# A change to a kernel

A Trainium2 kernel in Tile. Each change is traced through the code before it is run; then its result is given, and at the end why.

## The inputs

From the reference program:

~~~python
D_MODEL = 1024
BATCH = 1
SEQ = 1024
DEPTH = 2
GRID_W = 64
CTX_LEN = 256
N_ATT_HEADS = 4
ATT_HEAD_DIM = 64
ATT_V_DIM = 2 * ATT_HEAD_DIM
QK_WIDTH = N_ATT_HEADS * 2 * ATT_HEAD_DIM
ATT_WIDTH = N_ATT_HEADS * ATT_V_DIM
CONV_WIDTH = D_MODEL // 4
CONV_WIDTH_K = 3
FOURIER_WIDTH = D_MODEL // 4
FOURIER_GROUPS = 4
FOURIER_GROUP_DIM = FOURIER_WIDTH // FOURIER_GROUPS
MIX_WIDTH = ATT_WIDTH + CONV_WIDTH + FOURIER_WIDTH
IN_WIDTH = 2 * QK_WIDTH + ATT_WIDTH + 3 * CONV_WIDTH + FOURIER_WIDTH
SPLITS = (QK_WIDTH, 2 * QK_WIDTH, 2 * QK_WIDTH + ATT_WIDTH,
          2 * QK_WIDTH + ATT_WIDTH + CONV_WIDTH,
          2 * QK_WIDTH + ATT_WIDTH + 2 * CONV_WIDTH,
          2 * QK_WIDTH + ATT_WIDTH + 3 * CONV_WIDTH)
D_FF = 4 * D_MODEL
Q_BLOCK = 128
ROPE_BASE = 10000.0
LN_EPS = 1e-5
RMS_EPS = 1e-5
DEEPNORM_ALPHA = (2 * DEPTH) ** 0.25
DEEPNORM_BETA = (8 * DEPTH) ** -0.25
kernel_name = "hymba_diffattn_conv_fnet_deepnorm_trunk"
def setup_inputs(seed: int = 0) -> dict:
    key = jax.random.key(seed)
    ks = jax.random.split(key, 20)
    f32 = jnp.float32
    D = D_MODEL
    x = jax.random.normal(ks[0], (BATCH, SEQ, D), f32)
    c = jax.random.normal(ks[1], (BATCH, D), f32)
    ctx = jax.random.normal(ks[2], (BATCH, CTX_LEN, D), f32)
    c_ctx = jax.random.normal(ks[3], (D,), f32)
    w_mod = jax.random.normal(ks[4], (DEPTH, D, 6 * D), f32) * D ** -0.5
    b_mod = jax.random.normal(ks[5], (DEPTH, 6 * D), f32) * 0.02
    col_scale = jnp.ones((IN_WIDTH,), f32).at[2 * QK_WIDTH:2 * QK_WIDTH + ATT_WIDTH].set(DEEPNORM_BETA)
    w_in = jax.random.normal(ks[6], (DEPTH, D, IN_WIDTH), f32) * D ** -0.5 * col_scale
    diff_lambda = jax.random.normal(ks[7], (DEPTH, 4, ATT_HEAD_DIM), f32) * 0.1
    subln_w = 1.0 + 0.02 * jax.random.normal(ks[8], (DEPTH, ATT_V_DIM), f32)
    conv_w = jax.random.normal(ks[9], (DEPTH, CONV_WIDTH_K, CONV_WIDTH), f32) * CONV_WIDTH_K ** -0.5
    conv_b = jax.random.normal(ks[10], (DEPTH, CONV_WIDTH), f32) * 0.02
    w_out = jax.random.normal(ks[11], (DEPTH, MIX_WIDTH, D), f32) * MIX_WIDTH ** -0.5 * DEEPNORM_BETA
    ln1_g = 1.0 + 0.02 * jax.random.normal(ks[12], (DEPTH, D), f32)
    ln1_b = 0.02 * jax.random.normal(ks[13], (DEPTH, D), f32)
    w_up = jax.random.normal(ks[14], (DEPTH, D, D_FF), f32) * D ** -0.5 * DEEPNORM_BETA
    w_down = jax.random.normal(ks[15], (DEPTH, D_FF, D), f32) * D_FF ** -0.5 * DEEPNORM_BETA
    ln2_g = 1.0 + 0.02 * jax.random.normal(ks[16], (DEPTH, D), f32)
    ln2_b = 0.02 * jax.random.normal(ks[17], (DEPTH, D), f32)
    return {"x": x, "c": c, "ctx": ctx, "c_ctx": c_ctx, "w_mod": w_mod, "b_mod": b_mod,
            "w_in": w_in, "diff_lambda": diff_lambda, "subln_w": subln_w, "conv_w": conv_w,
            "conv_b": conv_b, "w_out": w_out, "ln1_g": ln1_g, "ln1_b": ln1_b, "w_up": w_up,
            "w_down": w_down, "ln2_g": ln2_g, "ln2_b": ln2_b}
def setup_inputs(seed=0):
    import zlib
    import numpy as np
    out = dict(_drawn_inputs(seed))
    spreads = {}
    factors = {'b_mod': 2.808, 'diff_lambda': 3.539, 'subln_w': 8.0, 'conv_b': 8.0}
    for name, (base, spread) in spreads.items():
        noise = np.random.default_rng([zlib.crc32(name.encode()), seed]).standard_normal(out[name].shape)
        drawn = base * np.exp(spread * noise) if base else spread * noise
        out[name] = __import__('jax').numpy.asarray(drawn.astype(out[name].dtype))
    for name, factor in factors.items():
        out[name] = (out[name] * factor).astype(out[name].dtype)
    return out
~~~

## The kernel

This version passes the check below. Parts that the changes do not touch are left out, as marked.

~~~python
import math
import numpy as np
import concourse.bacc as bacc
import concourse.bass as bass
import concourse.tile as tile
from concourse import mybir
from concourse.bass_utils import run_bass_kernel_spmd
F32 = mybir.dt.float32
F32R = mybir.dt.float32r
AF = mybir.ActivationFunctionType
ALU = mybir.AluOpType
AX = mybir.AxisListType
# ... lines 13 to 15 left out
SEQ = 1024
CTX = 256
TOK = SEQ + CTX
DEPTH = 2
NH = 4
FF = 4096
KT = D // 128
NFF = FF // 128
ALPHA = (2 * DEPTH) ** 0.25
# ... lines 25 to 30 left out
ORDER = ["k0 u0 u1 F k2 q0 c0 g0 k1 v0 c1 q1 q2 g1 q3 k3 v1", "k0 q0 v0 F u0 c0 g0 k1 q1 u1 c1 g1 k2 q2 k3 q3 v1"]
WQ = 2
BG = 4
DB = (1, 4, 5, 6, 7, 8)
UO = (0, 1, 1, 2, 3, 4, 4, 5)
UE = (0, 0, 1, 2, 3, 3, 4, 5)
RY = 1
PRE = 4
BGD = 1
PREK = 5
BGS = 3
FT = 0
# ... lines 43 to 48 stand in the diff
WOE = 1
WO = ((0, 0), (0, 1), (2, 0), (2, 1), (4, 0), (4, 1), (6, 0), (6, 1))
MANA = None
LAG = 3
HLOAD = (4, 1)
VLOAD = (2, 0)
SLICES = (3, 5, 8)
SQ = 'scalar'
def host_layout(a):
# ... lines 58 to 61 left out
    o["xT"] = xa.T.reshape(KT, 128, TOK)
# ... lines 63 to 80 left out
    o["lnr"] = ln
    o["lnc"] = ln.reshape(2, 4, KT, 128).transpose(3, 0, 1, 2)
    o["sub"] = a["subln_w"].T
    o["dl"] = a["diff_lambda"].reshape(1, 512)
    return {k: np.ascontiguousarray(v) for k, v in o.items()}
def const_arrays():
# ... lines 87 to 91 left out
    t = np.arange(SEQ)
# ... lines 93 to 112 left out
def chunks(n):
    out = []
    c = 0
    while c < n:
        out.append((c, min(512, n - c)))
        c += 512
    return out
class Prog:
    def __init__(self, nc, tc, a, out, pools):
        self.nc, self.tc, self.a, self.out = nc, tc, a, out
        self.cp, self.sp, self.pp, self.dp = pools
# ... lines 124 to 131 left out
    def nm(self, s):
        self.n += 1
        return f"{s}_{self.n}"
    def s5(self, dt=F32, shape=(128, 1280)):
        return self.sp.tile(list(shape), dt, tag="s5", bufs=self.N5, name=self.nm("a"))
    def s4(self, dt=F32, shape=(128, 1024)):
        return self.sp.tile(list(shape), dt, tag="s4", bufs=self.N4, name=self.nm("b"))
# ... lines 139 to 144 left out
    def p3(self):
        t = self.pp.tile([128, 3, 512], F32, tag="p3", bufs=2, name=self.nm("p"))
        return t.rearrange("p a b -> p (a b)")
    def p1(self):
        return self.pp.tile([128, 512], F32, tag="p1", bufs=2, name=self.nm("q"))
# ... lines 150 to 152 left out
    def load(self, dst, src):
        if dst.dtype == F32R:
            dst = dst.bitcast(F32)
        self.last_load = self.nc.sync.dma_start(dst, src).ins
# ... lines 157 to 160 left out
    def lo(self, out, x, hi, eng=None):
        (eng or self.nc.vector).tensor_tensor(out, x, hi, op=ALU.subtract)
    def mm3(self, out, lh, ll, rh, rl, start, stop):
        mm = self.nc.tensor.matmul
        mm(out, lh, rh, start=start, stop=False)
        mm(out, lh, rl, start=False, stop=False)
        mm(out, ll, rh, start=False, stop=stop)
    def wq_push(self, src, shape, los=None):
        self.wsrc.append((src, shape, los))
    def wq_fill(self, depth, eng=None):
        while self.wsrc and len(self.wrdy) < depth:
            src, shape, los = self.wsrc.pop(0)
            self.wrdy.append(self.wblock(src, shape, eng, los))
    def wget(self):
        self.wq_fill(1)
        return self.wrdy.pop(0)
    def run_bg(self, n):
        while n > 0 and self.bg:
            try:
                n -= next(self.bg[0])
            except StopIteration:
                self.bg.pop(0)
    def flush_bg(self):
        while self.bg:
            self.run_bg(1)
        while self.modtail:
            self.tailq.append(self.modtail.pop(0))
        self.flush_tails()
    def setup(self):
        nc = self.nc
        c = self.s4(F32, [128, KT, 2])
        self.load(c, self.a["cT"])
# ... lines 193 to 198 left out
        nc.vector.tensor_scalar(self.sT, self.sT, 1.0, None, op0=ALU.add)
# ... lines 200 to 207 left out
        self.grow = {}
# ... lines 209 to 232 left out
    def mod_jobs(self, idx):
# ... lines 234 to 237 left out
        def job(q, kt):
            cs = slice(256 * q, 256 * q + 256)
            def load():
                w = self.sp.tile([128, 2, 256], F32, tag="mw", bufs=2, name=self.nm("w"))
                with self.tc.issue_after(self.anchor):
                    self.load(w, self.a["wmr"][idx, :, kt:kt + 2, cs])
                return w
# ... lines 245 to 268 left out
        for load, run in self.mod_jobs(idx):
# ... lines 270 to 279 left out
        for i, (_, run) in enumerate(jobs):
# ... lines 281 to 288 left out
        ps = self.tailp()
# ... lines 290 to 310 left out
    def fold(self, l, which, lc, ch, vecs):
        nc = self.nc
        A = self.sm([128, 2, KT], bufs=4, tag="fold")
        B = self.sm([128, 2, KT], bufs=4, tag="fold")
        for v in vecs:
            nc.vector.tensor_tensor(A[:, v], self.lnc[:, lc, which], self.modc[:, l, ch + 1, v], op=ALU.mult)
            nc.vector.tensor_tensor(B[:, v], self.lnc[:, lc, which + 1], self.modc[:, l, ch + 1, v], op=ALU.mult)
            nc.vector.tensor_tensor(B[:, v], B[:, v], self.modc[:, l, ch, v], op=ALU.add)
        return A, B
    def first_xmod(self):
        nc = self.nc
        X, raw, wm, pm, rs = [], {}, {}, {}, {}
# ... lines 323 to 345 left out
        def fold(k):
            pt = self.p1()
            for i in range(2):
                nc.tensor.matmul(pt[:, 2 * i:2 * i + 2], rs[k][:, 128 * i:128 * i + 128], self.fold4,
                                 start=True, stop=True)
            for i in range(2):
                nc.vector.tensor_scalar(self.modc[:, 0, i, :, k], pt[:, 2 * i:2 * i + 2],
                                        self.bmc[:, 0, i, k:k + 1], float(i), op0=ALU.add, op1=ALU.add)
            x = raw.pop(k)[2]
            for v, sl in ((0, slice(0, SEQ)), (1, slice(SEQ, TOK))):
                nc.vector.tensor_scalar(x[:, sl], x[:, sl], self.modc[:, 0, 1, v, k:k + 1],
                                        self.modc[:, 0, 0, v, k:k + 1], op0=ALU.mult, op1=ALU.add)
            hi = self.s5(F32R)
            lo = self.s5(F32R)
            nc.scalar.copy(hi, x)
            h = TOK if k < KT - 1 else 640
            self.lo(lo[:, :h], x[:, :h], hi[:, :h], nc.gpsimd)
            if h < TOK:
                self.lo(lo[:, h:], x[:, h:], hi[:, h:])
            X.append((hi, lo))
        def part(kt, b):
# ... lines 367 to 374 left out
        ps = [self.p3(), self.p3()]
        self.wq_push(self.a["wi"][0, FB0], [128, KT, 128])
        self.wq_push(self.a["wi"][0, FB0 + 1], [128, KT, 128])
        W = []
        for i in range(KT + 2):
# ... lines 380 to 382 left out
            if i == 1:
                W = [self.wget(), self.wget()]
# ... lines 385 to 395 left out
        hi = self.s4(F32R, shape)
        lo = (los or self.s4)(F32R, shape)
# ... lines 398 to 400 left out
    def proj(self, X, n, bg=0):
        wh, wl = self.wget()
        self.wq_fill(self.WQ)
        ps = self.p3()
# ... lines 405 to 412 left out
    def pre(self, X, groups, per, ahead=0):
        ws = [self.wget() for _ in range(2)]
        self.wq_fill(ahead)
        ps = [None, None]
        for g in groups:
            if g is None:
                yield True
                continue
            c, w = g
            for i in range(2):
                if ps[i] is None:
                    ps[i] = self.p3()
                for kt in range(KT):
                    xh, xl = X[kt]
                    self.mm3(ps[i][:, c:c + w], ws[i][0][:, kt], ws[i][1][:, kt], xh[:, c:c + w], xl[:, c:c + w],
                             kt == 0, kt == KT - 1)
                    if kt % per == per - 1:
                        yield False
        self.ready = ps
# ... lines 432 to 443 left out
        hi = self.s5(F32R)
        lo = self.s5(F32R)
# ... lines 446 to 452 left out
    def vproj(self, X, l, pair):
# ... lines 454 to 456 left out
        for t in range(TOK // 128):
            ps = self.p1()
            sl = slice(128 * t, 128 * t + 128)
# ... lines 460 to 471 left out
    def mt_store(self, kt, hi, lo, n):
        g, i = self.MTG[kt]
        self.store(self.MT[g][0][i, :, :n], hi[:, :n])
        self.store(self.MT[g][1][i, :, :n], lo[:, :n])
    def mix_out(self, x, kt, n):
        hi = self.s5(F32R)
        lo = self.s5(F32R)
# ... lines 479 to 483 left out
        ps = self.proj(X, n)
# ... lines 485 to 488 left out
        ps = self.proj(X, n)
# ... lines 490 to 501 left out
        ps = self.proj(X, n)
# ... lines 503 to 543 left out
    def fourier2(self, n):
# ... lines 545 to 565 left out
        for b in range(2):
            hi, lo = comps[b]
            po = self.p3()
            for r0 in range(0, nr, 2):
# ... lines 570 to 578 left out
                for i in range(2):
                    sl = slice(128 * (r0 + i), 128 * (r0 + i) + 128)
# ... lines 581 to 593 left out
    def in_proj(self, X, l, PS=None):
        if MANA:
            with self.tc.manual_schedule(engines=MANA):
                self.in_proj_units(X, l, PS)
        else:
            self.in_proj_units(X, l, PS)
# ... lines 600 to 612 left out
    def in_proj_units(self, X, l, PS):
# ... lines 614 to 618 left out
        self.MT = [[self.dr([c, 128, TOK]) for _ in range(2)] for c in (4, 3, 1)]
# ... lines 620 to 625 left out
        st = {}
        for u in units:
# ... lines 628 to 641 left out
            elif u == "v0":
                for _ in self.vproj(X, l, 0):
                    pass
            elif u[0] == "u":
                st["z", b] = self.conv_u(X, n)
            elif u[0] == "c":
                st["y", b] = self.conv_gc(X, l, b, n, st["z", b])
            elif u[0] == "g":
                self.conv_gb(X, b, n, st["y", b])
# ... lines 651 to 653 left out
    def v_load(self, h):
        v = self.s4(F32, [128, 8, 128]), self.s4(F32, [128, 2, 128])
        c = slice(128 * (h % 2), 128 * (h % 2) + 128)
        self.load(v[0], self.Vd[h // 2][:, :8, c])
        self.load(v[1], self.Vd[h // 2][:, 8:, c])
        return v
    def head_load(self, h, l):
        n = TOK if l == 0 else SEQ
# ... lines 662 to 664 left out
        for p in range(2):
            r = slice(64 * p, 64 * p + 64)
            q = self.s5(F32R)
            self.load(q[0:64, :n], qh[r, :n])
            self.load(q[64:128, :n], ql[r, :n])
            k = self.s5(F32R), self.s5(F32R)
            for i in range(2):
                self.load(k[0][64 * i:64 * i + 64], kh[r])
                self.load(k[1][64 * i:64 * i + 64], kl[r])
            Q.append(q)
            K.append(k)
        return Q, K
    def att_S(self, h, qb, keys, p):
        nc = self.nc
        Q, K = self.heads[h]
        k0 = 128 * keys[0]
        nkey = 128 * len(keys)
        qs = slice(128 * qb, 128 * qb + 128)
        ps = self.p3()
        for c, w in chunks(nkey):
            ks = slice(k0 + c, k0 + c + w)
# ... lines 686 to 690 left out
    def att_C(self, l, h, b, sums):
        nc = self.nc
        Q, K = self.heads[h]
        qs = slice(SEQ + 128 * b, SEQ + 128 * b + 128)
        ks = slice(SEQ, TOK)
        ps = self.p3()
# ... lines 697 to 702 left out
        e = self.s4(F32, [128, 512])
# ... lines 704 to 708 left out
    def att_mixc(self, l, e, S):
# ... lines 710 to 713 left out
        nc.vector.scalar_tensor_tensor(e[:, :256], e[:, 256:512], cf, e[:, :256], op0=ALU.mult, op1=ALU.add)
    def att_X(self, ps, mx, nkey, s):
        e = self.s5()
        self.nc.scalar.activation(e[:, :nkey], ps[:, :nkey], AF.Exp, bias=mx, accum_out=s)
        return e
    def att_mix(self, l, nkey, E, S, w):
# ... lines 720 to 723 left out
        if w:
            nc.vector.scalar_tensor_tensor(E[0][:, :w], E[1][:, :w], cf, E[0][:, :w], op0=ALU.mult, op1=ALU.add)
        if nkey > w:
            r = slice(w, nkey)
            nc.gpsimd.tensor_scalar(E[1][:, r], E[1][:, r], cf, 0.0, op0=ALU.mult, op1=ALU.add)
            nc.gpsimd.tensor_tensor(E[0][:, r], E[1][:, r], E[0][:, r], op=ALU.add)
    def att_T(self, E, Ec, aT, b, g):
        nc = self.nc
        pt = self.p1().rearrange("p (a q) -> p a q", q=128)
        src = [E[0][:, c:c + 128] for c in range(512 * g, min(512 * g + 512, TOK), 128)]
# ... lines 734 to 736 left out
        for i, e in enumerate(src):
# ... lines 738 to 744 left out
    def att_AV(self, h, qb, ctx, aT, oT):
# ... lines 746 to 758 left out
        else:
            nc.vector.tensor_copy(oT[:, 128 * qb:128 * qb + 256], po[:, :256])
            if ctx:
                nc.vector.tensor_copy(oT[:, SEQ:TOK], po[:, 256:512])
    def att_stat(self, n, oT, sums, m, split=False):
        nc = self.nc
        nb = n // 128
        sq = self.s5()
# ... lines 767 to 776 left out
        ps = self.p1()
# ... lines 778 to 783 left out
        nc.vector.scalar_tensor_tensor(ms, pv, 1.0 / 128, ms, op0=ALU.mult, op1=ALU.add)
        nc.gpsimd.tensor_tensor(ms, ms, self.mhalf[:, :nb], op=ALU.pow)
        yield
    def att_fin(self, l, h, oT, sums, m):
        nc = self.nc
        n = TOK if l == 0 else SEQ
# ... lines 790 to 795 left out
        yield
        dm = self.dr([10, 128])
        self.store(dm[0:nb], mr[0:nb])
        mb = self.s5()
        self.load(mb[:, :n], dm.rearrange("a b -> (a b)")[None, :n].to_broadcast([128, n]))
        yield
        nc.gpsimd.tensor_tensor(oT[:, :n], oT[:, :n], mb[:, :n], op=ALU.mult)
        yield
# ... lines 804 to 809 stand in the diff
                                       op0=ALU.mult, op1=ALU.subtract)
        yield
        self.mt_store(h, hi, lo, n)
    def att_last(self, l, oT, sums, m):
# ... lines 814 to 820 stand in the diff
                t = c // 128 + i
                nc.tensor.transpose(pt[:, 128 * i:128 * i + 128], m[:, t:t + 1].to_broadcast([128, 128]),
                                    self.ident)
            cs = slice(c, c + w)
            nc.vector.scalar_tensor_tensor(oT[:, cs], oT[:, cs], self.sub[:, l:l + 1], pt[:, :w],
                                           op0=ALU.mult, op1=ALU.mult)
            nc.scalar.copy(hi[:, cs], oT[:, cs])
            self.lo(lo[:, cs], oT[:, cs], hi[:, cs])
# ... lines 829 to 835 stand in the diff
            for j in range(4):
                for b in range(2):
                    jobs.append((h, 2 * j, b, l == 0 and j == CT[h]))
        st = {}
        tails = []
        self.vh = {}
        def run_tails():
            for f in list(tails):
                try:
                    next(f)
                except StopIteration:
                    tails.remove(f)
        def v1(k):
            for _ in range(k):
                try:
                    next(self.v1)
                except StopIteration:
                    pass
        N = len(jobs)
        avq = []
        def av():
# ... lines 857 to 862 stand in the diff
            k = i - LAG
            if 0 <= k < N:
                kh, kqb, kb, kc = jobs[k]
                if kb == 0:
                    st["aT", kh, kqb] = [self.s4(F32, [128, 4, 256]) for _ in range(3)]
                E, Ec = st[k][0], st[k][2]
                T = [self.att_T(E, Ec and Ec[0], st["aT", kh, kqb], kb, g) for g in range(3)]
            def t(g):
                if g < len(T):
                    next(T[g])
            def c(g):
                if g < len(T):
                    next(T[g], None)
            if i < N:
                h, qb, b, ctx = jobs[i]
                if qb == 0 and b == 0:
                    st["h", h] = (self.s5(), self.sm([128, 10], bufs=3, tag="sums"),
                                  self.sm([128, 10], bufs=3, tag="mrow"))
# ... lines 881 to 886 stand in the diff
                v1(V1[1 + 2 * i])
            t(0)
            av()
            c(0)
            if i < N:
                e0 = self.att_X(*a0, TOK, S[0])
            if 0 < i <= N:
                j = st[i - 1]
                self.att_mix(l, TOK, j[0], j[1], MIXD if i < N - 1 else MIXE)
                if j[2]:
                    self.att_mixc(l, *j[2])
            if i < N:
# ... lines 899 to 906 stand in the diff
                e1 = self.att_X(*a1, TOK, S[1])
# ... lines 908 to 914 stand in the diff
                if h + 1 < NH:
                    if (qb, b) == HLOAD:
                        self.heads[h + 1] = self.head_load(h + 1, l)
                    if (qb, b) == VLOAD:
                        self.vh[h + 1] = self.v_load(h + 1)
                if h == NH - 1 and (qb, b) in WO:
                    self.wq_fill(1 + len(self.wrdy), WOE and self.nc.gpsimd)
            if 0 <= k < N:
                st.pop(k)
                if kb == 1:
                    avq.append(self.att_AV(kh, kqb, kc, st.pop(("aT", kh, kqb)), st["h", kh][0]))
                elif kh and kqb == 2:
# ... lines 927 to 938 stand in the diff
        for i in range(2):
            nc.vector.bn_stats(st[:, i], y[:, 512 * i:512 * i + 512])
        mv = self.sm([128, 2], bufs=4, tag="mv")
        nc.vector.bn_aggr(mv, st)
        r = self.sm([128, 1], bufs=12)
        nc.vector.tensor_scalar(r, mv[:, 1:2], LN_EPS, None, op0=ALU.add)
        nc.gpsimd.tensor_tensor(r, r, self.mhalf[:, 0:1], op=ALU.pow)
        m = self.sm([128, 1], bufs=12)
        nc.vector.scalar_tensor_tensor(m, mv[:, 0:1], -1.0, r, op0=ALU.mult, op1=ALU.mult)
        return r, m, mv[:, 0:1]
    def layernorm(self, y):
        r, m, _ = self.stats(y)
        self.nc.scalar.activation(y, y, AF.Identity, bias=m, scale=r)
    def bcast(self, ap):
        t = self.s4()
        self.load(t, ap.to_broadcast([128, D]))
        return t
    def to_T(self, ys, A, B, v, X, t0):
        nc = self.nc
        w = 128 * len(ys)
        for kp in range(KT // 2):
            pt = self.p1()
            tmp = self.s4(F32, [128, 512])
            for k in range(2):
                kt = 2 * kp + k
                for i, y in enumerate(ys):
                    nc.tensor.transpose(pt[:, w * k + 128 * i:w * k + 128 * i + 128],
                                        y[:, 128 * kt:128 * kt + 128], self.ident)
            for k in range(2):
                kt = 2 * kp + k
                hi, lo = X[kt]
                sl = slice(t0, t0 + w)
                pk = pt[:, w * k:w * k + w]
                tk = tmp[:, w * k:w * k + w]
                nc.scalar.activation(hi[:, sl], pk, AF.Identity, bias=B[:, v, kt:kt + 1],
                                     scale=A[:, v, kt:kt + 1])
                if k:
                    nc.vector.tensor_scalar(tk, pk, A[:, v, kt:kt + 1], B[:, v, kt:kt + 1],
                                            op0=ALU.mult, op1=ALU.add)
                else:
                    nc.scalar.activation(tk, pk, AF.Identity, bias=B[:, v, kt:kt + 1],
# ... lines 980 to 1092 stand in the diff
        G = {}
        def job(q, t):
            cs = slice(512 * q, 512 * q + 512)
            def load():
                if q not in G:
                    G[q] = [[self.sp.tile([128, 256], F32, tag="ma", bufs=4, name=self.nm("m")) for _ in range(2)]
                            for _ in range(2)]
                    for i in range(2):
                        c = slice(512 * q + 256 * i, 512 * q + 256 * i + 256)
                        for j in range(2):
                            self.load(G[q][j][i], self.a["lnr"][l, j:j + 1, c].to_broadcast([128, 256]))
                w = self.sp.tile([128, 2, 256], F32, tag="mw", bufs=2, name=self.nm("w"))
                self.load(w.rearrange("p a b -> p (a b)"), self.yn[t][:, cs])
                return w
            def run(w):
                for i in range(2):
                    nc.vector.tensor_tensor(w[:, i], w[:, i], G[q][0][i], op=ALU.mult)
                    nc.vector.tensor_tensor(w[:, i], w[:, i], G[q][1][i], op=ALU.add)
# ... lines 1111 to 1114 left out
            return load, run
        return [job(q, t) for q in range(2) for t in range(T)]
    def mlp_seq(self, l):
        seq = [("u", 0), ("u", 1), ("u", 2)]
        J = NFF // 2
        for j in range(J - 1 - l):
            seq.append(("d", j))
            seq += [("u", f) for f in (2 * j + 3, 2 * j + 4) if f < NFF]
        if l:
            seq.append(("u", NFF - 1))
        return seq
    def mlp_push(self, l):
        self.WQ = 2
        for k, i in self.mlp_seq(l):
            if k == "u":
                self.wq_push(self.a["wu"][l, i], [128, KT, 128])
            else:
                for e in range(2):
                    self.wq_push(self.a["wd"][l, 2 * i + e], [128, D])
    def mlp(self, X2, l):
        with self.tc.manual_schedule():
            self.mlp_steps(X2, l)
    def wload(self):
        if self.wsrc:
            src, shape, _ = self.wsrc.pop(0)
            raw = self.s4(F32, shape)
            self.load(raw, src)
            self.wraw.append(raw)
    def wconv(self, eng=None, late=False):
        if self.wraw:
            raw = self.wraw.pop(0)
            hi, lo = self.s4(F32R, raw.shape), self.s4(F32R, raw.shape)
            self.nc.scalar.copy(hi, raw)
            self.wlo = lambda: self.lo(lo, raw, hi, eng)
            if not late:
                self.wlo()
            self.wrdy.append((hi, lo))
    def mlp_steps(self, X2, l):
        nc = self.nc
        n = TOK if l == 0 else SEQ
        T = n // 128
        nd = NFF // 2 - 1 - l
        self.acc = []
        self.gs = {}
        self.wraw = []
# ... lines 1160 to 1162 left out
        jobs = self.resid_jobs(l, T)
# ... lines 1164 to 1167 left out
        tails = []
        def lo():
            if los:
                los.pop(0)()
        def evac(f, ps, split=False):
            r, hi, lw = self.s5(), self.s5(F32R), self.s5(F32R)
            H[f] = hi, lw
            for c, w in chunks(n) if split else [(0, n)]:
# ... lines 1176 to 1179 left out
                los.append(lambda s=s: self.lo(lw[:, s], r[:, s], hi[:, s]))
        def back(k=1):
            for _ in range(k):
                next(bg, None)
        def tail():
            while self.tailq:
                tails.append(self.tailq.pop(0))
            for f in list(tails):
                if next(f, 0) == 0:
                    tails.remove(f)
        def u(f, tasks, split=False):
            wh, wl = self.wrdy.pop(0)
            ps = self.p3()
            self.tailp = self.p1
            h = 0
            for c, w in chunks(n):
                for k0 in (0, 4):
                    for kt in range(k0, k0 + 4):
                        xh, xl = X2[kt]
                        self.mm3(ps[:, c:c + w], wh[:, kt], wl[:, kt], xh[:, c:c + w], xl[:, c:c + w],
# ... lines 1200 to 1205 left out
            while tails:
                tail()
            self.tailp = self.p3
# ... lines 1209 to 1212 left out
        def evac_part(f, ps, c, w):
            if f not in H:
                H[f] = self.s5(F32R), self.s5(F32R), self.s5()
# ... lines 1216 to 1220 left out
            los.append(lambda: self.lo(lw[:, s], r[:, s], hi[:, s]))
        def d(j, tasks, post=None):
            W = [self.wrdy.pop(0) for _ in range(2)]
            Hj = [H.pop(2 * j), H.pop(2 * j + 1)]
            for t in range(T):
                sl = slice(128 * t, 128 * t + 128)
                if j == 0:
                    self.acc.append(self.s4())
                for c in (0, 512):
                    ps = self.p1()
                    for i in range(2):
                        self.mm3(ps, Hj[i][0][:, sl], Hj[i][1][:, sl], W[i][0][:, c:c + 512], W[i][1][:, c:c + 512],
# ... lines 1233 to 1236 left out
                    else:
                        nc.vector.tensor_tensor(a, ps, a, op=ALU.add)
                if post:
                    post(t)
                for g in tasks.get(t, ()):
                    g()
            while tails:
                tail()
        xr = {}
        def rload(t):
            if t < T:
                xr[t] = self.s4()
                self.load(xr[t], self.X2d[t])
        def fold_res(t):
            if t < T:
# ... lines 1252 to 1273 left out
        ld, cv = self.wload, self.wconv
# ... lines 1275 to 1289 left out
        for j in range(nd):
            last = j == nd - 1
# ... lines 1292 to 1336 left out
    def finish_last(self, l, H, lo):
        nc = self.nc
        T = SEQ // 128
        lg = self.bcast(self.a["lnr"][l, 2:3])
        lb = self.bcast(self.a["lnr"][l, 3:4])
        W = self.lastW
        P = {}
        halves = (slice(0, 512), slice(512, 1024))
        def mm(t, c, r):
            sl = slice(128 * t, 128 * t + 128)
# ... lines 1347 to 1362 left out
        st, o = {}, {}
        for t in range(T):
# ... lines 1365 to 1370 left out
            for k, c in enumerate((0, 512)):
                mm(t, c, range(3, 4) if t == 0 else range(4))
                nc.vector.tensor_tensor(y[:, c:c + 512], P.pop((t, c)), y[:, c:c + 512], op=ALU.add)
# ... lines 1374 to 1378 left out
            if t == T - 1:
# ... lines 1380 to 1383 left out
            nc.vector.tensor_scalar(r, mv[:, 1:2], LN_EPS, None, op0=ALU.add)
            nc.gpsimd.tensor_tensor(r, r, self.mhalf[:, 0:1], op=ALU.pow)
            st[t] = r, mv
        x = self.s4()
        for c in halves:
            nc.vector.scalar_tensor_tensor(y[:, c], y[:, c], mv[:, 0:1], lg[:, c], op0=ALU.subtract, op1=ALU.mult)
        for c in halves:
            nc.vector.scalar_tensor_tensor(x[:, c], y[:, c], r, lb[:, c], op0=ALU.mult, op1=ALU.add)
            self.store(self.out[128 * t:128 * t + 128, c], x[:, c])
    def finish(self, l):
        with self.tc.manual_schedule():
            return self.finish_steps(l)
    def finish_steps(self, l):
        nc = self.nc
        T = TOK // 128
        A, B = self.fold(l + 1, 2, l, 0, (0, 1))
        W = {0: self.lastW, 1: []}
        X, F = [], []
        st, raws = {}, []
        self.xres = {}
        self.wraw = []
        def wraw(f):
            raw = self.s4()
            self.load(raw, self.a["wd"][l, f])
            raws.append(raw)
        def wmul(i):
            nc.gpsimd.tensor_tensor(raws[i], raws[i], self.gs[1], op=ALU.mult)
        def wconv():
            raw = raws.pop(0)
            hi, lo = self.s5(F32R, [128, D]), self.s5(F32R, [128, D])
            nc.scalar.copy(hi, raw)
            self.lo(lo, raw, hi, nc.gpsimd)
            W[1].append((hi, lo))
        def fin(t):
            r, mv = st.pop(t)
# ... lines 1419 to 1422 left out
            if t < 8:
                self.xres[t] = self.dr([128, D])
                self.store(self.xres[t], y)
        def down(t):
            sl = slice(128 * t, 128 * t + 128)
            y = self.acc[t]
            s6 = self.sm([128, 2, 6], bufs=3)
            for k, c in enumerate((0, 512)):
                ps = self.p1()
                for i in range(2):
                    hh, hl = self.lastH[i]
                    wh, wl = W[int(t >= 8)][i]
                    self.mm3(ps, hh[:, sl], hl[:, sl], wh[:, c:c + 512], wl[:, c:c + 512], i == 0, i == 1)
                nc.vector.tensor_tensor(y[:, c:c + 512], ps, y[:, c:c + 512], op=ALU.add)
                nc.vector.bn_stats(s6[:, k], y[:, c:c + 512])
                if k == 0 and t:
                    fin(t - 1)
# ... lines 1440 to 1442 left out
            nc.vector.tensor_scalar(r, mv[:, 1:2], LN_EPS, None, op0=ALU.add)
            nc.gpsimd.tensor_tensor(r, r, self.mhalf[:, 0:1], op=ALU.pow)
            st[t] = r, mv
        def turn(t0, nt, kts, pt):
            w = 128 * nt
            tmp = self.s4(F32, [128, len(kts), w])
            for i, kt in enumerate(kts):
                for j in range(nt):
                    nc.tensor.transpose(pt[:, w * i + 128 * j:w * i + 128 * j + 128],
                                        self.acc[t0 + j][:, 128 * kt:128 * kt + 128], self.ident)
            v = int(t0 >= 8)
            sl = slice(128 * t0, 128 * t0 + w)
            for i, kt in reversed(list(enumerate(kts))):
                hi, lo = X[kt]
                pk = pt[:, w * i:w * i + w]
                s, b = A[:, v, kt:kt + 1], B[:, v, kt:kt + 1]
                if kt % 2:
                    nc.vector.tensor_scalar(tmp[:, i], pk, s, b, op0=ALU.mult, op1=ALU.add)
                else:
                    nc.scalar.activation(tmp[:, i], pk, AF.Identity, bias=b, scale=s)
                    nc.scalar.activation(hi[:, sl], pk, AF.Identity, bias=b, scale=s)
                    self.lo(lo[:, sl], tmp[:, i], hi[:, sl], nc.gpsimd)
            for i, kt in enumerate(kts):
                if kt % 2:
                    hi, lo = X[kt]
                    nc.scalar.copy(hi[:, sl], tmp[:, i])
                    self.lo(lo[:, sl], tmp[:, i], hi[:, sl], nc.gpsimd)
        def part(i, kt, c, w):
            wh, wl = F[i]
            self.mm3(ps[i][:, c:c + w], wh[:, kt], wl[:, kt], X[kt][0][:, c:c + w], X[kt][1][:, c:c + w],
                     kt == 0, kt == KT - 1)
        self.in_push(l + 1)
        wraw(NFF - 2)
        wraw(NFF - 1)
        for t in range(T):
            down(t)
            if t < 2:
                wmul(t)
                self.wload()
            if t in (2, 3):
                wconv()
            if t == 4:
                self.wconv(nc.gpsimd)
            if t == 4:
                X += [(self.s5(F32R), self.s5(F32R)) for _ in range(KT)]
            if 5 <= t <= 8:
                turn(0, 4, (2 * t - 10, 2 * t - 9), self.p3())
            if t == 8:
                self.wconv(nc.vector, True)
        self.wlo()
        fin(T - 1)
        F += [self.wrdy.pop(0), self.wrdy.pop(0)]
        ps = [self.p3(), self.p3()]
        seq = [(0, kt) for kt in range(FO)]
        for kt in range(FO, KT):
            seq += [(1, kt - FO), (0, kt)]
        seq += [(1, kt) for kt in range(KT - FO, KT)]
        for kt in range(KT):
            for i, k in seq[2 * kt:2 * kt + 2]:
                part(i, k, 0, 512)
            if kt >= FT:
                turn(4, 4, (kt - FT,), self.p1())
        for kt in range(KT):
            if kt < FT:
                turn(4, 4, (KT - FT + kt,), self.p1())
            for i in range(2):
                part(i, kt, 512, 512)
            if kt % 2 == 1:
                turn(8, 2, (kt - 1, kt), self.p1())
            if kt == 0:
                self.wload()
        self.wconv()
        for i in range(2):
            for kt in range(KT):
                part(i, kt, 1024, 256)
        self.ready = ps
        return X
def build(nc, a, out, upto=99):
    Prog.N5, Prog.N4 = 25, 20
    with tile.TileContext(nc, schedule_with_timeline_sim=True) as tc:
        with tc.tile_pool(name="cp", bufs=1) as cp, tc.tile_pool(name="sp", bufs=1) as sp, \
             tc.tile_pool(name="pp", bufs=1, space=PSUM) as pp, \
             tc.tile_pool(name="dp", bufs=1, space=DRAM) as dp:
            P = Prog(nc, tc, a, out, (cp, sp, pp, dp))
            with tc.manual_schedule():
                P.setup()
                X, PS = P.first_xmod()
            P.anchor = P.last_load
            P.small_loads()
            P.lam()
# ... lines 1533 to 1544 stand in the diff
                    step += 1
    return P
def kernel(**inputs):
    arr = host_layout(inputs)
    arr.update(const_arrays())
    nc = bacc.Bacc("TRN2", target_bir_lowering=False, num_devices=1, dynamic_dma_scratch_size=1024)
    a = {k: nc.dram_tensor(k, list(v.shape), F32, kind="ExternalInput").ap() for k, v in arr.items()}
    out = nc.dram_tensor("out", [SEQ, D], F32, kind="ExternalOutput").ap()
    build(nc, a, out)
    r = run_bass_kernel_spmd(nc, [arr], core_ids=[0])
    return np.asarray(r.results[0]["out"]).reshape(1, SEQ, D)
~~~

## The check

Each version is built for the chip and then run in the instruction-level simulator with its race detector on. The run must end, and the outputs must be finite and agree with the reference within bounds. A version can fail by a data race, a semaphore race, a deadlock, NaN or inf, wrong values, a read of memory that it has not written, or a refusal by the build. The simulator fills memory that was never written with NaN and refuses most reads of bytes that still belong to an earlier tile. Tile gives a tile its slot at its first write; tiles of one tag take their slots in the order in which the code first writes them, while other ready work may be reordered; a deadlock over slots is found when the kernel is built.

## Change 1, to the kernel above

~~~diff
--- before.py
+++ after.py
@@ -43,6 +43,9 @@
 FL = 2
 FO = 4
 MIXD = 512
+OKT = (4, 5, 6, 7, 0, 1, 2, 3)
+FI = ((0, 0, 0), (0, 1, 1), (0, 1, 1), (1, 1, 1))
+FE = (1, 1, 1, 1, 1, 1)
 MIXE = 512
 CT = (3, 3, 3, 3)
 V1 = (1, 2, 1, 2, 1, 2, 1)
@@ -804,6 +807,7 @@
         yield
         hi = self.s5(F32R)
         lo = self.s5(F32R)
+        self.hl[h] = hi, lo
         nc.scalar.activation(hi[:, :n], oT[:, :n], AF.Copy, scale=self.sub[:, l:l + 1])
         yield
         nc.vector.scalar_tensor_tensor(lo[:, :n], oT[:, :n], self.sub[:, l:l + 1], hi[:, :n],
@@ -814,7 +818,7 @@
         nc = self.nc
         n = TOK if l == 0 else SEQ
         yield from self.att_stat(n, oT, sums, m, True)
-        hi, lo = self.last
+        hi, lo = self.hl[3]
         for c, w in chunks(n):
             pt = self.p1()
             for i in range(w // 128):
@@ -829,7 +833,7 @@
             yield
     def attention(self, l):
         with self.tc.manual_schedule():
-            self.attention_steps(l)
+            return self.attention_steps(l)
     def attention_steps(self, l):
         jobs = []
         for h in range(NH):
@@ -857,6 +861,8 @@
             if avq and next(avq[0]):
                 tails.append(avq.pop(0))
         keys = range(10)
+        self.hl = {}
+        O = self.out_proj_setup(l)
         v1(V1[0])
         for i in range(N + LAG + 1):
             T = []
@@ -881,6 +887,11 @@
                 sums = st["h", h][1]
                 S = [sums[:, qb + b:qb + b + 1], self.sm([128, 1], bufs=12)]
             run_tails()
+            if i == N:
+                O.start()
+            if i >= N:
+                run_tails()
+                O.fill(FI[i - N][0])
             if i < N:
                 a0 = self.att_S(h, qb + b, keys, 0)
             if i < 3:
@@ -899,8 +910,12 @@
                 a1 = self.att_S(h, qb + b, keys, 1)
             if i < 3:
                 v1(V1[2 + 2 * i])
+            if i >= N:
+                O.fill(FI[i - N][1])
             t(1)
             av()
+            if i >= N:
+                O.fill(FI[i - N][2])
             t(2)
             c(1)
             if i < N:
@@ -908,7 +923,7 @@
                 st[i] = (e0, e1), S, self.att_C(l, h, b, sums) if ctx else None
             c(2)
             if i == 2:
-                for kt in range(KT):
+                for kt in OKT:
                     self.wq_push(self.a["wo"][l, kt], [128, D], self.s5)
                 self.vh[0] = self.v_load(0)
             if i < N:
@@ -927,12 +942,21 @@
                     tails.append(self.att_fin(l, kh - 1, *st["h", kh - 1]))
         while avq:
             av()
+            O.fill(FE[0])
         run_tails()
-        self.last = self.s5(F32R), self.s5(F32R)
-        self.fin = self.att_last(l, *st["h", NH - 1])
-        next(self.fin)
-        self.wq_fill(8)
-        self.tails = tails
+        self.hl[3] = self.s5(F32R), self.s5(F32R)
+        fin = self.att_last(l, *st["h", NH - 1])
+        for k in FE[1:]:
+            next(fin, None)
+            run_tails()
+            O.fill(k)
+        for _ in fin:
+            pass
+        self.mt_store(3, *self.hl[3], TOK if l == 0 else SEQ)
+        while tails:
+            run_tails()
+        O.fill(99)
+        return O.finish()
     def stats(self, y):
         nc = self.nc
         st = self.sm([128, 2, 6], bufs=3)
@@ -980,113 +1004,128 @@
                                          scale=A[:, v, kt:kt + 1])
                 self.lo(lo[:, sl], tk, hi[:, sl], nc.gpsimd)
             yield
-    def out_proj(self, l):
+    def out_proj_setup(self, l):
         nc = self.nc
         n = TOK if l == 0 else SEQ
         T = n // 128
-        W = [self.wget() for kt in range(KT)]
-        A, B = self.fold(l, 0, l, 3, (0, 1) if l == 0 else (0,))
-        if l:
-            lg = self.bcast(self.a["lnr"][l - 1, 2:3])
-            lb = self.bcast(self.a["lnr"][l - 1, 3:4])
-            nc.scalar.mul(lg, lg, ALPHA)
-            nc.scalar.mul(lb, lb, ALPHA)
+        W, ld, gs, X2, xr, ys = {}, {}, {}, [], {}, {}
+        st = {}
         self.yn = {}
-        gs = {}
-        X2 = []
-        ld = {}
-        work = []
-        def step(k=1):
-            for _ in range(k):
-                if work:
-                    try:
-                        next(work[0])
-                    except StopIteration:
-                        work.pop(0)
-                        step()
-        def mload(t, parts=((0, 4, 8), (1, 0, 3))):
+        def mload(t, parts):
             sl = slice(128 * t, 128 * t + 128)
             if t not in ld:
-                ld[t] = (self.s4(F32R, [128, KT, 128]), self.s4(F32R, [128, KT, 128]), self.p3())
+                ld[t] = [self.s4(F32R, [128, KT, 128]), self.s4(F32R, [128, KT, 128])]
             for g, k0, k1 in parts:
                 for i in range(2):
-                    self.load(ld[t][i][:, k0:k1], self.MT[g][i][:, :, sl].rearrange("k p t -> p k t"))
-        order = (4, 5, 6, 7, 0, 1, 2, 3)
-        def mms(t, c, part=3):
+                    self.load(ld[t][i][:, k0:k1], self.MT[g][i][0:k1 - k0, :, sl].rearrange("k p t -> p k t"))
+        def rload(t):
+            if t < T:
+                v = int(t >= 8)
+                if v not in gs:
+                    gs[v] = self.bcast(self.grow[(l, 2, v)])
+                xr[t] = self.s4()
+                self.load(xr[t], self.xres[t])
+        def mms(t, c, kts):
+            if len(ld[t]) < 3:
+                ld[t].append(self.p3())
             mh, ml, ps = ld[t]
             sl = slice(128 * t, 128 * t + 128)
-            for i, kt in enumerate(order):
-                if (i < 7 and part & 1) or (i == 7 and part & 2):
-                    lh, ll = (mh[:, kt], ml[:, kt]) if i < 7 else (self.last[0][:, sl], self.last[1][:, sl])
-                    self.mm3(ps[:, c:c + 512], lh, ll, W[kt][0][:, c:c + 512],
-                             W[kt][1][:, c:c + 512], i == 0, i == KT - 1)
+            for kt in kts:
+                if kt not in W:
+                    W[kt] = self.wget()
+                lh, ll = mh[:, kt], ml[:, kt]
+                if kt in (2, 3) and t < 2:
+                    lh, ll = self.hl[kt][0][:, sl], self.hl[kt][1][:, sl]
+                self.mm3(ps[:, c:c + 512], lh, ll, W[kt][0][:, c:c + 512],
+                         W[kt][1][:, c:c + 512], kt == OKT[0], kt == OKT[-1])
+        pieces = [(t, c, OKT[k:k + 2]) for k in (0, 2, 4) for t in (0, 1) for c in (0, 512)]
+        pieces += [(t, c, (2,)) for t in (0, 1) for c in (0, 512)]
+        def start():
+            for t in range(2):
+                mload(t, ((0, 4, 8), (1, 0, 2)))
+            st["AB"] = self.fold(l, 0, l, 3, (0, 1) if l == 0 else (0,))
+            self.mlp_push(l)
+        def fill(k):
+            while k > 0 and pieces and (len(pieces) > 4 or 2 in self.hl):
+                mms(*pieces.pop(0))
+                k -= 1
         def post(t):
             ps = ld.pop(t)[2]
             v = int(t >= 8)
-            if v not in gs:
-                gs[v] = self.bcast(self.grow[(l, 2, v)])
-            xr = self.s4()
-            self.load(xr, self.xres[t])
+            x = xr.pop(t)
             y = self.s4()
+            if l:
+                nc.gpsimd.tensor_tensor(x, x, st["lg"], op=ALU.mult)
+                nc.gpsimd.tensor_tensor(x, x, st["lb"], op=ALU.add)
             nc.vector.tensor_tensor(y, ps[:, :D], gs[v], op=ALU.mult)
             if l:
-                nc.gpsimd.tensor_tensor(xr, xr, lg, op=ALU.mult)
-                nc.gpsimd.tensor_tensor(xr, xr, lb, op=ALU.add)
-                nc.vector.tensor_tensor(y, y, xr, op=ALU.add)
+                nc.vector.tensor_tensor(y, y, x, op=ALU.add)
             else:
-                nc.vector.scalar_tensor_tensor(y, xr, ALPHA, y, op0=ALU.mult, op1=ALU.add)
+                nc.vector.scalar_tensor_tensor(y, x, ALPHA, y, op0=ALU.mult, op1=ALU.add)
             self.layernorm(y)
             self.yn[t] = self.dr([128, D])
             self.store(self.yn[t], y)
-            return y
-        self.mlp_push(l)
-        ys = {}
-        for t in range(2):
-            mload(t, ((0, 4, 8),))
-        for f in self.tails:
-            for _ in f:
-                pass
-        for t in range(2):
-            mload(t, ((1, 0, 3),))
-        mms(0, 0, 1)
-        next(self.fin)
-        mms(0, 512, 1)
-        next(self.fin)
-        mms(1, 0, 1)
-        for _ in self.fin:
+            ys[t] = y
+        work = []
+        def step():
+            if work:
+                try:
+                    next(work[0])
+                except StopIteration:
+                    work.pop(0)
+                    step()
+        def turn(t):
+            work.append(self.to_T([ys.pop(t), ys.pop(t + 1)], *st["AB"], int(t >= 8), X2, 128 * t))
+        def finish():
+            if l:
+                for k, j in (("lg", 2), ("lb", 3)):
+                    st[k] = self.bcast(self.a["lnr"][l - 1, j:j + 1])
+                    nc.scalar.mul(st[k], st[k], ALPHA)
+            rload(0)
+            rload(1)
+            self.wraw = []
+            for t in range(T):
+                if t + 2 < T:
+                    mload(t + 2, ((0, 4, 8), (1, 0, 3), (2, 3, 4)))
+                if t == T - 1:
+                    self.wload()
+                for c in (0, 512):
+                    if t < 2:
+                        mms(t, c, (3,))
+                    else:
+                        for k in (0, 4):
+                            mms(t, c, OKT[k:k + 4])
+                            step()
+                post(t)
+                rload(t + 2)
+                if t == 1:
+                    X2.extend((self.s5(F32R), self.s5(F32R)) for _ in range(KT))
+                if t % 2 and t < T - 1:
+                    turn(t - 1)
+                if t == T - 1:
+                    self.wconv()
+                    self.wload()
+                    self.wconv()
+            while work:
+                step()
+            turn(T - 2)
+            if l == 0:
+                groups = [(0, 512), (512, 512), None, (1024, 256)]
+            else:
+                groups = [(0, 512), (512, 256), None, (768, 256)]
+            k = 0
+            for f in self.pre(X2, groups, PRE):
+                k += 1
+                if f:
+                    while work:
+                        step()
+                elif k >= PREK:
+                    step()
+            return X2
+        class O:
             pass
-        mms(1, 512, 1)
-        for t in range(T):
-            if t >= 2:
-                mload(t)
-            if t == T - 1:
-                self.wq_fill(1)
-            for c in (0, 512):
-                mms(t, c, 2 if t < 2 else 3)
-                step()
-            if t == T - 1:
-                self.wq_fill(2)
-            ys[t] = post(t)
-            if t == 1:
-                X2 += [(self.s5(F32R), self.s5(F32R)) for _ in range(KT)]
-            if t % 2 == 0 and t >= 2:
-                work.append(self.to_T([ys.pop(t - 2), ys.pop(t - 1)], A, B, int(t - 2 >= 8), X2, 128 * (t - 2)))
-        last = self.to_T([ys.pop(T - 2), ys.pop(T - 1)], A, B, int(T - 2 >= 8), X2, 128 * (T - 2))
-        while work:
-            step()
-        if l == 0:
-            groups = [(0, 512), (512, 512), None, (1024, 256)]
-        else:
-            groups = [(0, 512), (512, 256), None, (768, 256)]
-        k = 0
-        for f in self.pre(X2, groups, PRE, 1):
-            k += 1
-            if f:
-                for _ in last:
-                    pass
-            elif k >= PREK:
-                next(last, None)
-        return X2
+        O.start, O.fill, O.finish = start, fill, finish
+        return O
     def resid_jobs(self, l, T):
         nc = self.nc
         self.X2d = {t: self.dr([128, D]) for t in range(T)}
@@ -1533,12 +1572,12 @@
             P.xres = {t: a["xn"][128 * t:128 * t + 128] for t in range(10)}
             step = 0
             for l in range(DEPTH):
-                for f in (lambda: P.in_proj(X, l, PS if l == 0 else None), lambda: P.attention(l), lambda: P.out_proj(l),
+                for f in (lambda: P.in_proj(X, l, PS if l == 0 else None), lambda: P.attention(l), lambda: None,
                           lambda: P.mlp(X2, l), lambda: None if l else P.finish(l)):
                     if step >= upto:
                         return P
                     r = f()
-                    if step % 5 == 2:
+                    if step % 5 == 1:
                         X2 = r
                     if step % 5 == 4:
                         X = r
~~~

### Trace

**Step 1. Hunks.**
- Constants `OKT`, `FI`, `FE`.
- `att_fin`: records its s5 pair in `self.hl[h]`. `att_last`: takes `self.hl[3]`.
- `attention`: returns the steps' value, still under `manual_schedule`.
- `attention_steps`: builds `O`, calls `O.start`/`O.fill` at i >= N, uses a new weight order, and has a new end that stores head 3 and calls `O.finish()`.
- `out_proj` becomes `out_proj_setup`: tag s4 (20 slots) for `ld`, `xr`, `gs`, `lg`, `lb`, `y`; tag p3 (2) for accumulators; p1 (2) and s4 in `to_T`; DRAM `MT`.
- `build`: the out_proj step becomes empty, and X2 comes from step 1.

**Step 2. Are the weights consumed in the order pushed?** The push is `for kt in OKT`. `mms` fills `W[kt]` by `self.wget()` as kt is first met. Pieces go (4,5), (6,7), (0,1), (2), then (3) in `finish`, which is OKT order. `WO` has eight entries in head 3, each with `wq_fill(1 + len(self.wrdy))`, so eight blocks are ready before `mlp_push` at i = 32 adds more. The match is exact.

**Step 3. Are DRAM reads of MT preceded by writes?** Head 1's `att_fin` is appended at kh = 2, kqb = 2, kb = 0: k = 18, i = 21. It gets steps at i = 22 to 32, eleven in all, before `O.start()`. The printed `att_fin` needs about six beyond `att_stat`, whose yield count is partly unseen. Heads 2 and 3 are read from MT only for t >= 2, after `mt_store(3, ...)` and `while tails`. For t < 2, kt 2 and 3 come from `self.hl`. The slice `[0:k1 - k0]` gives 4, 2, 3 or 1 rows, within groups of 4, 3, 1. `MTG[3]` is in an unseen line.

**Step 4. Is hl[2] read before it is written?** The guard is `2 in self.hl`, set one step before `lo` is written. Head 2's tail is appended at i = 29 and gets ten steps by i = 35. Fills there total 7 pieces, and the kt = 2 pieces are numbers 13 to 16. By then `lo` is written.

**Step 5. PSUM while filling.** `ld[0]` and `ld[1]` take both p3 slots from i = 33 on. Later printed users, `att_T` and `att_last`, use `p1`. The pool of `po` in `att_AV` is in omitted lines; its uses stop at column 512, which fits either tag. That stays open and is not used in the verdict.

**Step 6. `pre(X2, groups, PRE)` now fills 0 ahead, formerly 1.** `u` in the MLP pops `self.wrdy`. Whether the MLP's opening loads its own first block is in omitted lines, so nothing is claimed.

**Step 7. Tag s4 at the attention tail.** At layer 0, i = 33: W hi 8, `ld` 4, `vh[3]` 2, the aT of pair 28/29 3, two `att_C` tiles 2, making 19. Pair 30/31's first aT makes 20, and later ones can use slots freed as AV consumes the earlier pair and as the `att_C` tile is transposed. Tight, but no cycle is shown by the printed lines.

**Step 8. Tag s4 in `finish`, layer 1.** Is there room at every trip? The long holders are W hi 8 (`hi = self.s4(F32R, shape)`; only `lo` goes to s5), `gs[0]` 1, `lg` and `lb` 2: 11 slots, all needed to the last tile.
- Before t = 0: `xr[0]`, `xr[1]` 2, making 13 (`ld[0]`, `ld[1]` have had their last matmuls in the fills).
- t = 0: `mload(2)` makes 15, `y0` makes 16. `xr[0]` frees; `rload(2)` leaves 16.
- t = 1: `mload(3)` makes 18. `y1` makes 19; `xr[1]` frees and `rload(3)` follows. Held: 11 + `ld[2]`, `ld[3]` 4 + `xr[2]`, `xr[3]` 2 + `y0`, `y1` 2 = 19. `turn(0)` queues the transposes of y0 and y1.
- t = 2: `mload(4)` writes two tiles. The hi tile takes slot 20; the lo tile is the 21st and waits.

**Step 9. What can free a slot for the lo tile of `ld[4]`?** W, gs, lg and lb do not. `y0`, `y1` free after the fourth `to_T` step; `xr[2]` after `post(2)`; `ld[3]` at t = 3. The earliest by program order is `ld[2]`, after the last matmul of `mms(2, 512, OKT[4:8])`, or y0/y1, whose last transposes come later still.

**Step 10. Does the tensor queue reach that matmul?** The order at t = 2 is: mms(2, 0, 4..7), step; mms(2, 0, 0..3), step; mms(2, 512, 4..7), step; mms(2, 512, 0..3), step. Each step is one `kp` of `to_T`, which takes `pt = self.p1()` and `tmp = self.s4(...)`.
- kp = 0 and kp = 1 take both p1 slots.
- kp = 2 transposes come third and need kp 0's `pt` released. Its readers include `nc.scalar.activation(tk, pk, ...)`, whose output is `tmp`.
- That `tmp` is an s4 tile first written after `ld[4]`'s lo tile in code order, so it cannot get a slot before that tile does.

The cycle is: kp 2 transposes wait for p1; p1 waits for tmp 0's write; tmp 0 waits behind `ld[4]` lo; `ld[4]` lo waits for `ld[2]`'s release; that release needs mms(2, 512, 0..3), which stands behind kp 2 on the tensor queue. The whole of `finish` runs inside `with self.tc.manual_schedule():`, so the code's order on that queue is kept. Formerly there was no prefetch of `ld`: `mload(t)` came at its own trip, and `xr` was allocated inside `post`, so four or more slots were spare.

**Step 11. Does layer 0 escape it?** Without `lg`, `lb` the same point holds 17 + 2 = 19, and one tmp fits. So layer 0's early trips go through, and layer 1 (T = 8) is where it closes.

**Step 12. Weighing.** Indices, weight order and DRAM order hold as far as printed. The s4 cycle of steps 8 to 10 follows from printed lines alone and would be found when the kernel is built, ahead of any simulated value. The open points of steps 5 and 6 rank below it. The forecast is a deadlock over slots.

Verdict before the run: it deadlocks (chance of passing: 13 in 100).

### Result

The version deadlocked.

~~~text
DeadlockException: Deadlock detected!
Tile b_2923_17383 (needed by I-17385, InstDMACopy from kernel.py::159) is waiting for a slot of tag 's4' of pool 'sp' (bufs=20); all of that tag's slots are held by b_2726_16605, b_2746_16670, b_2760_16727, b_2778_16788, b_2794_16847, b_2812_16909, b_2827_16969, b_2846_17042, b_2883_17286, b_2884_17289, b_2885_17292, b_2888_17298, b_2889_17299, b_2890_17312, b_2896_17330, b_2897_17332, b_2898_17333, b_2899_17346, b_2905_17364, b_2922_17382.
Tile q_2929_17451 (needed by I-17453, InstMatmult from kernel.py::989) is waiting for a slot of tag 'p1' of pool 'pp' (bufs=2); all of that tag's slots are held by q_2925_17403, q_2927_17427.
If the tiles on a line above must be live at the same time, raise bufs= for their tag or give some of them another tag.
  line 1592, in kernel: build(nc, a, out)
  line 1561, in build: with tile.TileContext(nc, schedule_with_timeline_sim=True) as tc:
~~~

## Trying a fix

Steps 8 to 10 found it: `b_2923` is the lo tile of `ld[4]` in layer 1, refused beside its hi tile `b_2922`, and `q_2929` is the third `to_T` step's `pt`. The repair moves the prefetch past `ld[t]`'s last matmul.

~~~diff
--- before.py
+++ after.py
@@ -1086,6 +1086,4 @@
             self.wraw = []
             for t in range(T):
-                if t + 2 < T:
-                    mload(t + 2, ((0, 4, 8), (1, 0, 3), (2, 3, 4)))
                 if t == T - 1:
                     self.wload()
@@ -1097,4 +1095,6 @@
                             mms(t, c, OKT[k:k + 4])
                             step()
+                if t + 2 < T:
+                    mload(t + 2, ((0, 4, 8), (1, 0, 3), (2, 3, 4)))
                 post(t)
                 rload(t + 2)
~~~

At t = 2 in layer 1 there are 11 long holders, four `ld` tiles, two `xr` and two `y`: 19, so one `tmp` fits and is freed within its step. Later trips stay at 20 or below, and each wait is for a release earlier in the code. Each tile is still prefetched one whole trip ahead. The risk is a second fault in layer 1's MLP or in the values, which the deadlock hid; tag s5 counts 24 of 25 here. Chance of passing: 83 in 100.

The patched version passed the check.

The run confirms that the deadlock is gone and that no second fault shows; the patched version was not run on a chip. The patch cures the fault. In the code the load of `ld[t + 2]` now comes after trip t's matmuls, in layer 0 too, which had room for the earlier place (step 11). Calling `step()` only after a trip's last `mms` would be another place to mend, untried here.

## Why change 1 failed

Rule: an unplaced tile holds back the first writes of later tiles of its tag, so some slot must come free for it without them, whether the dependence would run through data, another tag's slots or an in-order queue. The check's slot rule and `manual_schedule` give both orders. Before the change, `mload(t)` stood in its own trip from t = 2 on and `xr` was allocated inside `post`, so the scratch of `to_T` always found a slot.

On a chip. The build stops while the instructions are being ordered, so no program exists and nothing reaches a chip.

The trace in hindsight. Steps 8 to 10 decided it, and their count at t = 2 holds. Step 10 has two false remarks. "Formerly there was no prefetch of `ld`" holds from t = 2 on alone; tiles 0 and 1 were loaded ahead of the loop. The other is "four or more slots were spare". In the former layer 1, at t = 4, W, `lg`, `lb` and `gs[0]` hold 11, `ld[4]` 2 and `y0` to `y3` 4, since two steps a trip leave `y0`, `y1` unfinished: 17 held, three spare. Step 5 is one round early: `FI[1]` fills two pieces at i = 33, both of t = 0, so `ld[1]` takes the second `p3` slot only at i = 34; nothing in the verdict rests on it. Steps 3, 5 and 6 rested partly on left-out lines (`MTG`, the pool of `po`, the MLP's first block), and step 7 left the tail as tight. The patched version keeps those lines and passed, so for the check all four doubts are settled without a fault.

To carry over. When a prefetch is moved ahead of the work that releases its tag's slots, count the live tiles of that tag at the busiest trip, scratch tiles first written after the prefetch included. Then see whether every release that could give the prefetch its slot depends on that scratch, through data, another tag's slots or an in-order queue.
